# A change to a kernel

A Trainium2 kernel in raw Bass. Each change is traced through the code before it is run; then its result is given, and at the end why.

## The inputs

From the reference program:

~~~python
D_MODEL = 1024
BATCH = 1
SEQ = 256
DEPTH = 1
DEC_BATCH = 8
DEC_SEQ = 8
PAST_LEN = 2048
PAGE_SIZE = 128
W_LRU = D_MODEL
N_LRU_BLOCKS = 8
LRU_BLOCK = W_LRU // N_LRU_BLOCKS
CONV_WIDTH = 4
LRU_C = 8.0
RWKV_HEAD = 64
N_RWKV_HEADS = D_MODEL // RWKV_HEAD
W_RWKV = N_RWKV_HEADS * RWKV_HEAD
LORA_W = 64
LORA_A = 64
LORA_G = 160
RWKV_COLS = 3 * W_RWKV + LORA_W + LORA_A + LORA_G
GN_EPS = 64e-5
IN_COLS = 2 * W_LRU + RWKV_COLS + 2 * D_MODEL
N_GROUPS = 4
EXPERTS_PER_GROUP = 8
N_EXPERTS = N_GROUPS * EXPERTS_PER_GROUP
D_EXPERT = 256
TOP_K_INNER = 2
NORM_EPS = 1e-6
kernel_name = 'hawk_rwkv7_hier_moe_step'
~~~

The reference program's inputs, by name, type and shape:

~~~text
x_prompt: float32 [1, 256, 1024]
x_sample: float32 [8, 8, 1024]
state_conv: float32 [1, 8, 3, 1024]
state_lru: float32 [1, 8, 1024]
state_shift: float32 [1, 8, 3360]
state_wkv: float32 [1, 8, 16, 64, 64]
norm1: float32 [1, 1024]
w_in: float32 [1, 1024, 7456]
conv_w: float32 [1, 4, 1024]
conv_b: float32 [1, 1024]
lru_wx: float32 [1, 8, 128, 128]
lru_bx: float32 [1, 1024]
lru_wa: float32 [1, 8, 128, 128]
lru_ba: float32 [1, 1024]
lru_a_param: float32 [1, 1024]
rwkv_mu: float32 [1, 3360]
rwkv_w0: float32 [1, 1024]
rwkv_w2: float32 [1, 64, 1024]
rwkv_a0: float32 [1, 1024]
rwkv_a2: float32 [1, 64, 1024]
rwkv_g2: float32 [1, 160, 1024]
rwkv_k_k: float32 [1, 1024]
rwkv_k_a: float32 [1, 1024]
rwkv_r_k: float32 [1, 16, 64]
rwkv_ln_w: float32 [1, 1024]
rwkv_ln_b: float32 [1, 1024]
w_out: float32 [1, 1024, 1024]
norm2: float32 [1, 1024]
router_group: float32 [1, 1024, 4]
router_group_b: float32 [1, 4]
router_expert: float32 [1, 1024, 32]
router_expert_b: float32 [1, 32]
exp_gate: float32 [1, 32, 1024, 256]
exp_up: float32 [1, 32, 1024, 256]
exp_down: float32 [1, 32, 256, 1024]
final_norm: float32 [1024]
~~~

## The kernel

This version passes the check below. Parts that the changes do not touch are left out, as marked.

~~~python
from contextlib import ExitStack
import concourse.bass as bass
from concourse import mybir
F32 = mybir.dt.float32
I32 = mybir.dt.int32
U32 = mybir.dt.uint32
ALU = mybir.AluOpType
ACT = mybir.ActivationFunctionType
AX = mybir.AxisListType
P = 128
D = 1024
KC = D // P
NPROMPT = 256
NB, TB = 8, 8
NSAMPLE = NB * TB
N = NPROMPT + NSAMPLE
TILES = [(0, 128), (128, 128), (256, 64)]
HEAD = 64
PAIRS = 8
CH = 64
NCH = NPROMPT // CH
RWKV = 3 * D + 64 + 64 + 160
NMU = 27
GN_EPS = 64e-5
EPS = 1e-6
E_M05 = 0.6065306597126334
NG, NE_G, NE, DE = 4, 8, 32, 256
CAP = 64
NOV = (2 * N) // (CAP + 1)
ROWS = (NE + NOV) * CAP
COL = {"lx": 0, "ly": D, "r": 2 * D, "k": 3 * D, "v": 4 * D, "gl": 2 * D + RWKV, "gr": 3 * D + RWKV}
NEXT = ("zw", "r", "za", "k", "v", "ss", "lx")
TURN = [("ly", "a"), ("bon", "a"), ("zw", "a"), ("za", "a"), ("r", "a"), ("k", "a"), ("v", "a"), ("gl", "a"),
        ("gx", "a"), ("ga", "a"), ("ss", "d"), ("g", "d"), ("gr", "a"), ("mean", "d"), ("lx", "a"), ("var", "a")]
class Products:
    def __init__(self, order, before):
        self.names, self.engines = [n for n, _ in order], [e for _, e in order]
        self.order, self.before = order, [x[1] for x in before]
    def bank(self, name):
        return (len(self.before) + self.names.index(name)) % 2
    def made(self, i, name):
        return i * len(TURN) + (len(self.before) + self.names.index(name) + 1)
    def taken(self, i, j):
        e = self.engines[j]
        return e, i * sum(x == e for _, x in TURN) + (self.before.count(e) + self.engines[:j + 1].count(e))
AHEAD = Products([(n, dict(TURN)[n]) for n in ("r", "zw", "za", "k", "v", "ss", "lx")], [])
FULL = Products(TURN, AHEAD.order)
LAST = Products([x for x in TURN if x[0] not in NEXT], AHEAD.order)
VEC = {"conv_w": 0, "conv_b": 32, "lru_bx": 40, "lru_ba": 48, "a_param": 56, "w0": 64, "a0": 72,
       "k_k": 80, "k_a": 88, "r_k": 96, "ln_w": 104, "ln_b": 112, "norm1": 120}
CONST = {}
# ... lines 52 to 57 left out
NCONST = _at
NFIRST = CONST["blk"][0]
def make_consts():
# ... lines 61 to 64 left out
    def put(name, a):
        c[:a.shape[0], CONST[name][0]:CONST[name][0] + a.shape[1]] = a
    put("ident", (r == q) * 1.0)
    put("blk", (r // HEAD == q // HEAD) * 1.0)
    put("blkmean", (r // HEAD == q // HEAD) / HEAD)
    r6, q6 = r % CH, q[:, :CH]
    put("maskp", np.concatenate([r6 < q6, r6 <= q6], 1) * 1.0)
    same6 = r6 // TB == q6 // TB
    put("masks", np.concatenate([same6 & (r6 < q6), same6 & (r6 <= q6)], 1) * 1.0)
    lev = []
    for k in range(6):
        m = 1 << k
        lev.append((r6 // (2 * m) == q6 // (2 * m)) & (r6 // m % 2 == 1) & (q6 // m % 2 == 0))
    put("lev", np.concatenate(lev, 1) * 1.0)
    t = np.arange(N)
    start = np.where(t < NPROMPT, t % CH == 0, t % TB == 0)
    put("m0", np.tile(1.0 - start, (P, 1)))
    put("m1", np.tile(start * 1.0, (P, 1)))
    put("tri", (r < q) * 1.0)
    put("ones", np.ones((P, P)))
    put("bm", (r6 // TB == np.arange(8)[None]) * 1.0)
    put("i64", (r6 == q6) * 1.0)
    put("e64", np.tile(np.arange(NE) * CAP, (P, 1)))
    put("g4", np.tile(NG - np.arange(NG), (P, 1)))
    put("g8", np.tile(NE_G - np.arange(NE_G), (P, 1)))
    put("j9", np.tile(np.arange(NOV), (P, 1)))
    put("misc", np.tile([[-0.5 * E_M05, GN_EPS, EPS, 1.0]], (P, 1)))
# ... lines 92 to 94 left out
    def __init__(self, eng, sem, i=0, per=0, before=0):
        self.eng, self.sem, self.base, self.n = eng, sem, (i * per + before if per else 0), 0
    def go(self, ins):
        ins.then_inc(self.sem, 1)
        self.n += 1
    def wait(self):
        self.eng.wait_ge(self.sem, self.base + self.n)
    def step(self, ins):
        self.go(ins)
        self.wait()
DVE_AHEAD = 30
DVE_LRU, DVE_TAIL = 4, 5
DVE_PER = 53
def hawk_rwkv7_moe(nc, a, o):
    ctx = ExitStack()
    with ctx:
        def sb(name, shape, dt=F32):
            return ctx.enter_context(nc.sbuf_tensor(name, shape, dt))
        sems = {}
        def S(name):
            if name not in sems:
                sems[name] = ctx.enter_context(nc.semaphore("s_" + name))
            return sems[name]
        bank = [ctx.enter_context(nc.psum_tensor(f"bank{j}", [P, 512], F32)) for j in range(8)]
        consts = sb("consts_sb", [P, NCONST])
        def C(name):
            return consts[:, CONST[name][0]:CONST[name][1]]
        ident, blk = C("ident"), C("blk")
        lev = C("lev").rearrange("p (k t) -> p k t", k=6)
# ... lines 124 to 128 left out
        half = sb("half", [P, 32])
# ... lines 130 to 133 left out
        w2a2 = sb("w2a2", [P, P])
# ... lines 135 to 149 left out
        def part(*shape):
            n = 1
            for x in shape:
                n *= x
            v = wkv[:, at[0]:at[0] + n]
            at[0] += n
            names = "abcd"[:len(shape)]
            return v.rearrange(f"p ({' '.join(names)}) -> p {' '.join(names)}", **dict(zip(names, shape))) if len(shape) > 1 else v
# ... lines 158 to 172 left out
        am = scratch[:, 0:1280].rearrange("p (u e x c) -> p u e x c", u=5, e=2, x=2)
        Y, Yd = part(5, CH), part(4, 2, CH)
        X, W, AK = part(5, CH), part(5, CH), part(5, CH)
        TM = part(960)
        UV = part(10, HEAD)
        Sst = part(NCH, P)
        bk = vecs[:, 13 * N:15 * N].rearrange("p (u x c) -> p u x c", u=5, x=2)
        def chunks(ap):
            return ap.rearrange("p (u c) -> p u c", c=CH)
        def BK(u, e):
            j, h = u // 2, u % 2
            c = 768 + HEAD * e if u == 4 else 384 * j + 128 * e + HEAD * h
            return TM[:, c:c + HEAD]
        def TA(u):
            c = 896 if u == 4 else 384 * (u // 2) + 256 + HEAD * (u % 2)
            return TM[:, c:c + HEAD]
        def UVs(u, e):
            return 8 + e if u == 4 else 4 * (u // 2) + 2 * e + u % 2
        def at64(e):
            return slice(64 * e, 64 * e + 64)
        def place(u, e):
            return (at64(e), slice(256, N)) if u == 4 else (at64(u % 2), slice(CH * (2 * (u // 2) + e), CH * (2 * (u // 2) + e) + CH))
# ... lines 195 to 230 left out
        OH = [sb("OH1", [P, 3, NG, NE_G]), sb("OH2", [P, 3, NG, NE_G])]
# ... lines 232 to 242 left out
        xn2d = nc.dram_tensor("xn2d", (N, D), F32, kind="Internal").ap()
        tab = nc.dram_tensor("tab", (ROWS, 1), F32, kind="Internal").ap()
        ybuf = nc.dram_tensor("ybuf", (ROWS, D), F32, kind="Internal").ap()
# ... lines 246 to 248 left out
        def vcol(name, i, j=0):
            return vT[:, bass.ds(i + (VEC[name] + j), 1)]
        def tpbank(L, name):
            return bank[L.bank(name)][:, 0:N]
        def tp_ready(eng, L, i, name):
            eng.wait_ge(S("tp"), L.made(i, name))
        def taken(eng, L, i, name):
            e, n = L.taken(i, L.names.index(name))
            eng.wait_ge(S("taken_" + e), n)
        def seq(ap, at, pad, a0, a1):
            return ap[:, at:at + NB * (pad + TB)].rearrange("p (b t) -> p b t", b=NB)[:, :, a0:a1]
        def s88(ap):
            return ap.rearrange("p (b t) -> p b t", b=NB)
        w_in = a["w_in"][0].rearrange("(k p) n -> p k n", p=P)
        @block.sync
        def _(sp):
            for t in range(2):
                sp.dma_start(xt[:, t, :], a["x_prompt"][0, t * P:t * P + P, :]).then_inc(S("x_in"), 16)
            sp.dma_start(xt[0:64, 2, :], a["x_sample"].rearrange("b t d -> (b t) d")).then_inc(S("x_in"), 16)
            sp.dma_start(shrows, a["state_shift"][0]).then_inc(S("st_in"), 16)
            sp.dma_start(strows[0:24, :], a["state_conv"].rearrange("o b j d -> (o b j) d")).then_inc(S("st_in"), 16)
            sp.dma_start(strows[24:32, :], a["state_lru"][0]).then_inc(S("st_in"), 16)
            sp.dma_start(wbuf["lx"][:], w_in[:, :, 5 * D:5 * D + 128]).then_inc(S("w_lx"), 16)
            sp.dma_start(wbuf["ly"][:], w_in[:, :, 5 * D + 128:5 * D + 256]).then_inc(S("w_ly"), 16)
            sp.dma_start(wbuf["gl"][:, :, 0:32], w_in[:, :, 5 * D + 256:5 * D + 288]).then_inc(S("w_gl"), 16)
            sp.dma_start(consts[:, NFIRST:], a["consts"][:, NFIRST:]).then_inc(S("const_in"), 16)
            small = ((w2a2[0:64, :], a["rwkv_w2"][0]), (w2a2[64:128, :], a["rwkv_a2"][0]))
            lora = ((g2a[:], a["rwkv_g2"][0, 0:128]), (g2b[:], a["rwkv_g2"][0, 128:160]))
            heads = a["state_wkv"][0].rearrange("(b x) (q h) v k -> h x v b q k", h=2, x=2)
            def next_loads(i, p):
                if i is not None:
                    free(i, "lx")
                for n in ("r", "k", "v", "lx"):
                    src = w_in[:, :, bass.ds(p * P + COL[n], P)]
                    if i is None and n == "lx":
                        sp.wait_ge(S("pre_mm"), 3)
                    sp.dma_start(wbuf[n][:], src).then_inc(S("w_" + n), 16)
                for dst, src in small:
                    sp.dma_start(dst, src[:, bass.ds(p * P, P)]).then_inc(S("w2a2_in"), 16)
            def free(i, n):
                if isinstance(i, int) and i == 0:
                    sp.wait_ge(S("tp"), AHEAD.made(0, n))
                else:
                    sp.wait_ge(S("tp"), FULL.made(i + -1, n))
            def own_loads(i, first):
                for n in ["ly", "gl", "gr"]:
                    src = w_in[:, :, bass.ds(i * P + COL[n], P)]
                    if not first:
                        sp.wait_ge(S("tp"), FULL.made(i + -1, n))
                    sp.dma_start(wbuf[n][:], src).then_inc(S("w_" + n), 16)
                    if n == "ly":
                        if not first:
                            sp.wait_ge(S("s0t"), i)
                        for h in range(2):
                            for x in range(2):
                                src = heads[h, x, :, :, bass.ds(i, 1), :].rearrange("v b q k -> v b (q k)")
                                sp.dma_start(s0raw[at64(x), :, HEAD * h:HEAD * h + HEAD], src).then_inc(S("s0_in"), 16)
                for j, name in enumerate(("lru_wx", "lru_wa")):
                    src = a[name][0].rearrange("n d e -> d n e")[:, bass.ds(i, 1), :].rearrange("d n e -> d (n e)")
                    sp.dma_start(wxa[:, j, :], src).then_inc(S("wxa_in"), 16)
                for dst, src in lora:
                    src = src[:, bass.ds(i * P, P)]
                    sp.dma_start(dst, src).then_inc(S("g2_in"), 16)
            next_loads(None, 0)
            own_loads(0, True)
# ... lines 314 to 325 left out
            sp.dma_start(x1[0:64, 2, :], a["x_sample"].rearrange("b t d -> (b t) d")).then_inc(S("x1_in"), 16)
            sp.dma_start(norm2b, a["norm2"].broadcast_to([P, D])).then_inc(S("x1_in"), 16)
            def gu_src(name, e):
                return a[name][0].rearrange("e (p k) f -> p e (k f)", k=KC)[:, bass.ds(e, 1), :].rearrange("p e x -> p (e x)")
            def dn_src(e):
                return a["exp_down"][0].rearrange("e (j p) d -> p e j d", p=P)[:, bass.ds(e, 1)].rearrange("p e j d -> p (e j) d")
            def weights(j, e, sem, before=None):
                if before is not None:
                    sp.wait_ge(S("gu"), before)
                for g, name in enumerate(("exp_gate", "exp_up")):
                    sp.dma_start(wgu[j][:, g].rearrange("p k f -> p (k f)"), gu_src(name, e)).then_inc(S(sem), 16)
                if before is not None:
                    sp.wait_ge(S("dn"), before)
                sp.dma_start(wdn[j], dn_src(e)).then_inc(S(sem), 16)
# ... lines 340 to 356 left out
            sp.wait_ge(S("fin0"), 1)
            sp.dma_start(fnb, a["final_norm"].rearrange("(a d) -> a d", a=1).broadcast_to([P, D])).then_inc(S("fn_in"), 16)
            for t in range(2):
                sp.wait_ge(S("y_fin"), t + 1)
# ... lines 361 to 388 left out
            def gather(j, e, sem):
                pool.indirect_dma_start(xg[j], None, xn2d, bass.IndirectOffsetOnAxis(ap=e, axis=0)).then_inc(S(sem), 16)
# ... lines 391 to 399 left out
            def carry(cell):
                nc.gpsimd.tensor_tensor(ovf[0:1, cell:cell + 1], misc[0:1, 0:1], misc[0:1, 0:1], ALU.add).then_inc(S("o_idx"), 1)
# ... lines 402 to 418 left out
        def _(pe):
# ... lines 420 to 447 left out
            def room(L, i, name):
                j = L.names.index(name) - 2
                if j < 0 and L is not AHEAD:
                    L, i = (AHEAD, 0) if isinstance(i, int) and i == 0 else (FULL, i + -1)
                    j += len(L.names)
                if j >= 0:
                    e, n = L.taken(i, j)
                    pe.wait_ge(S("taken_" + e), n)
            def proj(L, i, name, p, k0=0, k1=KC, needs=None):
                if k0 == 0:
                    room(L, i, name)
                    pe.wait_ge(S("w_" + name), p * 16 + (32 if name in ("lx", "ly", "gl") else 16))
                for k in range(k0, k1):
                    if needs and k == k1 - 1:
                        needs()
                    q = mm(tpbank(L, name), wbuf[name][:, k, :], xnT[:, k, :], start=(k == 0), stop=(k == KC - 1))
                if k1 == KC:
                    q.then_inc(S("tp"), 1)
            def single(L, i, name, lhsT, rhs):
                room(L, i, name)
                mm(tpbank(L, name), lhsT, rhs, start=True, stop=True).then_inc(S("tp"), 1)
            def zw(L, i, p):
                pe.wait_ge(S("lw"), 1)
                pe.wait_ge(S("w2a2_in"), p * 32 + 32)
                single(L, i, "zw", w2a2[0:64, :], lw[0:64, 0, :])
            def za(L, i):
                single(L, i, "za", w2a2[64:128, :], lw[64:128, 0, :])
            def ss(L, i, p):
                pe.wait_ge(S("kk2"), p + 1)
                single(L, i, "ss", blk, kk2[:])
            def turned(out, top, x, unit):
                return mm(out, x, unit, start=True, stop=True) if top else tr(out, x, unit)
            def turn(i, first, last):
                L = LAST if last else FULL
# ... lines 482 to 485 left out
                def own(u, part):
                    e = 1 if part else 0
                    b = bank[2 + u % 2] if u < 4 else bank[7 if e else 4]
                    rows, cols = place(u, e)
                    c, n = 256 * (u // 2) + 128 * e if u < 4 else 0, cols.start // CH
                    if part == 0:
                        return mm(b[:, c:c + 128], bk[rows, n].rearrange("p x c -> p (x c)"), ar[rows, 0:2, cols], start=True, stop=True)
                    x = part - 1
                    return mm(b[at64(1 - x), c:c + 128], bk[rows, n, x], ar[rows, 0:2, cols], start=True, stop=True)
                for j in range(2):
                    for part in range(3):
                        for u in (2 * j, 2 * j + 1):
                            q = own(u, part)
                            if j == 1 and part == 2:
                                q.then_inc(S("big"), 1)
                for part in range(3):
                    q = own(4, part)
                q.then_inc(S("big"), 1)
                pe.wait_ge(S("rkk"), i + 1)
                single(L, i, "bon", blk, rkk[:])
                for j in range(2):
                    b, c0 = bank[5 + j], 128 * j
                    if not last:
                        if j == 0:
                            zw(L, i, i + 1)
                        else:
                            za(L, i)
                    for e in range(2):
                        cols = slice(c0 + CH * e, c0 + CH * e + CH)
                        turned(b[at64(e), 128 * e:128 * e + 128], e, bk[:, 2 * j + e, 0], ident)
                        turned(b[at64(1 - e), 128 * e:128 * e + 128], 1 - e, bk[:, 2 * j + e, 1], ident)
                        turned(b[at64(1 - e), 384:512], 1 - e, vm[:, cols], ident)
                    tr(b[:, 256:384], ar[:, 0, c0:c0 + 128], ident).then_inc(S("tm_ps"), 1)
                pe.wait_ge(S("am"), i * 3 + 3)
                for h in range(2):
                    unit = ident[:, at64(h)]
                    mm(bank[7][at64(h), 64 * h:64 * h + 64], bk[:, 4, 0], unit, start=True, stop=True)
                    mm(bank[7][at64(1 - h), 64 * h:64 * h + 64], bk[:, 4, 1], unit, start=True, stop=True)
                    mm(bank[7][at64(h), 128:192], ar[:, 0, 256:N], unit, start=True, stop=True)
# ... lines 525 to 528 left out
                    q = tr(bank[4][:, 128 * b:128 * b + 128], s0raw[:, b, :], ident)
                q.then_inc(S("s0t"), 1)
                def ahead(n, half, needs):
                    if n == "gl":
                        proj(L, i, n, i, 4 * half, 4 * half + 4, needs)
                    elif not last:
                        proj(L, i, n, i + 1, 4 * half, 4 * half + 4, needs)
                    else:
                        needs()
                def w_needs(k):
                    pe.wait_ge(S("lvX"), i * 5 + k)
                def x_needs(k):
                    pe.wait_ge(S("lvW"), i * 6 + k + 1)
                    if k < 5:
                        pe.wait_ge(S("lvY"), i * 6 + k)
                def level_w(k):
                    for u in range(5 if k < 3 else 4):
                        for e in range(2):
                            q = mm(bank[2][at64(e), 64 * u:64 * u + 64], am[at64(e), u, e, 0, :], X[at64(e), u, :] if k else C("i64")[at64(e), :],
                                   start=True, stop=True)
                    q.then_inc(S("lvA"), 1)
                def level_x(k):
                    for u in range(5 if k < 3 else 4):
                        for e in range(2):
                            q = mm(bank[3][at64(e), 64 * u:64 * u + 64], Y[at64(e), u, :], W[at64(e), u, :], start=True, stop=True)
                    q.then_inc(S("lvB"), 1)
                def akv_needs():
                    pe.wait_ge(S("tm"), i * 3 + 3)
                    w_needs(1)
                level_w(0)
                ahead("r", 0, akv_needs)
                for u in range(5):
                    for e in range(2):
                        q = mm(bank[5][at64(e), 64 * u:64 * u + 64], am[at64(1 - e), u, e, 0, :], UV[at64(1 - e), UVs(u, e), :],
                               start=True, stop=True)
                q.then_inc(S("akv"), 1)
                for k, n in ((1, "r"), (2, "k"), (3, "v"), (4, "gl")):
                    if k > 1:
                        ahead(n, 0, lambda: w_needs(k))
                    level_w(k)
                    ahead(n, 1, lambda: x_needs(k))
                    level_x(k)
# ... lines 571 to 581 left out
                mm(tpbank(L, "g"), g2a[:], lw[:, 1, :], start=True, stop=False)
                mm(tpbank(L, "g"), g2b[:], lw[0:32, 2, :], start=False, stop=True).then_inc(S("tp"), 1)
                for u in range(4):
                    for e in range(2):
                        q = mm(bank[3][at64(e), 64 * u:64 * u + 64], W[at64(e), u, :], Y[at64(e), u, :], start=True, stop=True)
                q.then_inc(S("lvB"), 1)
                room(L, i, "gr")
                pe.wait_ge(S("w_gr"), i * 16 + 16)
                def gate(k0, needs=None):
                    for k in range(k0, k0 + 2):
                        if needs and k == k0 + 1:
                            needs()
                        q = mm(tpbank(L, "gr"), wbuf["gr"][:, k, :], xnT[:, k, :], start=(k == 0), stop=(k == KC - 1))
                    if k0 == KC - 2:
                        q.then_inc(S("tp"), 1)
                def u_needs():
                    pe.wait_ge(S("akv_c"), i + 1)
                    pe.wait_ge(S("lvY"), i * 6 + 6)
                gate(0, u_needs)
                for u in range(5):
# ... lines 602 to 650 left out
                def lx(k0, k1):
                    for k in range(k0, k1):
                        q = mm(tpbank(L, "lx"), wbuf["lx"][:, k, :], xnT[:, k, :], start=(k == 0), stop=(k == KC - 1))
                    return q
# ... lines 655 to 674 left out
            def sample(b, i):
                for h in range(2):
                    c = slice(64 * h, 64 * h + 64)
                    q = mm(bank[7][c, 16 * b:16 * b + 16], s0T[c, b, :], ar[c, 1:3, 256 + TB * b:256 + TB * b + TB],
                           start=False, stop=True, skip_group_check=True)
                return q
# ... lines 681 to 706 left out
            def x2(t):
                n = TILES[t][1]
                pe.wait_ge(S("xn2"), t + 1)
                for j in range(2):
                    if t:
                        pe.wait_ge(S("xn2T"), 2 * t + j - 1)
                    for c in range(4):
                        d = (4 * j + c) * P
                        q = tr(bank[0 if j else 7][:, c * P:c * P + n], xn2[0:n, t, d:d + P], ident[0:n, 0:n])
                    q.then_inc(S("x2T_ps"), 1)
# ... lines 717 to 755 left out
            def T(b, src):
                for k in range(KC):
                    q = tr(b[:, CAP * k:CAP * k + CAP], src[:, k:D:KC], ident[0:CAP, 0:CAP])
                return q
            def GU(b, xT, w):
                for k in range(KC):
                    for f in range(2):
                        q = mm(b[64 * f:64 * f + 64, 0:256], xT[:, k, :], w[:, :, k, 128 * f:128 * f + 128],
                               start=(k == 0), stop=(k == KC - 1))
                return q
            def DN(b, w):
                for j in range(2):
                    for d in range(2):
                        q = mm(b[64 * d:64 * d + 64, :], hT[:, 64 * j:64 * j + 64], w[:, j, 512 * d:512 * d + 512],
                               start=(j == 0), stop=(j == 1))
                return q
# ... lines 772 to 820 left out
        def _(act):
            A = nc.scalar.activation
            act.dma_start(consts[:, 0:NFIRST], a["consts"][:, 0:NFIRST]).then_inc(S("first_in"), 16)
            for name, key in (("norm1", "norm1"), ("conv_w", "conv_w"), ("conv_b", "conv_b"), ("lru_bx", "lru_bx"),
# ... lines 825 to 832 left out
                else:
                    src = src.rearrange("o (c p) -> (o c) p", p=P)
                act.dma_start(vrows[VEC[name]:VEC[name] + n, :], src).then_inc(S("vec_in"), 16)
            act.wait_ge(S("zeroed"), 1)
            act.dma_start(murows[0:26, :], a["rwkv_mu"][0, 0:26 * P].rearrange("(c p) -> c p", p=P)).then_inc(S("st_in"), 16)
# ... lines 838 to 844 left out
            for t, (_, n) in enumerate(TILES):
                A(rowst[0:n, 3 + t:4 + t], rowst[0:n, t:t + 1], ACT.Sqrt, bias=misc[0:n, 2:3], scale=1.0 / D).then_inc(S("rms"), 1)
            act.wait_ge(S("vecc"), 1)
            A(lst[:, 0, :], vT[:, VEC["a_param"]:VEC["a_param"] + 8], ACT.Abs).then_inc(S("lsa"), 1)
            act.wait_ge(S("lsa"), 1)
            A(lst[:, 1, :], lst[:, 0, :], ACT.Exp, scale=-1.0).then_inc(S("lsa"), 1)
            act.wait_ge(S("lsa"), 2)
            A(lst[:, 2, :], lst[:, 1, :], ACT.Ln, bias=misc[:, 3:4]).then_inc(S("lsa"), 1)
            for j, (n, w) in enumerate((("r", 128), ("k", 128), ("v", 32))):
                act.wait_ge(S("pre_mm"), j + 1)
# ... lines 855 to 859 left out
            A(lw[:, 1, :], lw[:, 1, :], ACT.Tanh, scale=0.5)
            A(lw[0:32, 2, :], lw[0:32, 2, :], ACT.Tanh, scale=0.5).then_inc(S("lwt"), 1)
            def evac_pad(L, i, name, buf, pad):
                tp_ready(act, L, i, name)
                A(buf[:, pad:pad + 256], tpbank(L, name)[:, 0:256], ACT.Copy)
                A(seq(buf, pad + 256, pad, pad, pad + TB), s88(tpbank(L, name)[:, 256:N]), ACT.Copy).then_inc(S("taken_a"), 1)
            def evac_mix(L, i, p, n):
                act.wait_ge(S("mixed"), p * 3 + (1 + "rkv".index(n)))
                evac_pad(L, i, n, pad1[n], 1)
            def decay(L, i, p):
                if L is AHEAD:
                    tp_ready(act, L, i, "zw")
                    act.wait_ge(S("dve_pre"), 11)
                    A(tw[:], tpbank(L, "zw"), ACT.Tanh, bias=half[:, bass.ds(p, 1)], scale=0.5).then_inc(S("taken_a"), 1)
                taken(act, L, i, "zw")
                if L is not AHEAD:
                    act.wait_ge(S("ops"), i + 1)
                A(dec[:], tw[:], ACT.Exp, bias=misc[:, 0:1], scale=-0.5 * E_M05).then_inc(S("dec"), 1)
            def rate(L, i, p):
                tp_ready(act, L, i, "za")
                A(ta[:], tpbank(L, "za"), ACT.Tanh, bias=half[:, bass.ds(p + 8, 1)], scale=0.5).then_inc(S("taken_a"), 1)
            def key(p):
                act.wait_ge(S("mixed"), p * 3 + 5)
                A(kk2[:], km[:], ACT.Square, scale=vT[:, bass.ds(p + VEC["k_k"], 1)]).then_inc(S("kk2"), 1)
            def norm(L, i):
                taken(act, L, i, "ss")
                A(nrm[:], nrm[:], ACT.Sqrt).then_inc(S("nrm"), 1)
            def turn(i, first, last):
                L = LAST if last else FULL
                if not first:
                    act.wait_ge(S("supd"), i)
                tp_ready(act, L, i, "ly")
                A(ysq[:], tpbank(L, "ly"), ACT.Square)
                A(ysb[:], tpbank(L, "ly"), ACT.Copy).then_inc(S("taken_a"), 1)
                tp_ready(act, L, i, "bon")
                A(kk2[:], tpbank(L, "bon"), ACT.Copy).then_inc(S("taken_a"), 1)
                for j in range(2):
                    if not last:
                        if j == 0:
                            tp_ready(act, L, i, "zw")
                            A(tw[:], tpbank(L, "zw"), ACT.Tanh, bias=half[:, bass.ds(i + 1, 1)], scale=0.5).then_inc(S("taken_a"), 1)
                        else:
                            rate(L, i, i + 1)
                    b = bank[5 + j]
                    act.wait_ge(S("tm_ps"), i * 3 + (j + 1))
                    A(TM[:, 384 * j:384 * j + 384], b[:, 0:384], ACT.Copy)
                    for e in range(2):
                        q = A(UV[at64(1 - e), 4 * j + 2 * e:4 * j + 2 * e + 2, :],
                              b[at64(1 - e), 384:512].rearrange("p (h v) -> p h v", h=2), ACT.Copy)
                    q.then_inc(S("tm"), 1)
                act.wait_ge(S("tm_ps"), i * 3 + 3)
                A(TM[:, 768:960], bank[7][:, 0:192], ACT.Copy)
                for h in range(2):
                    q = A(UV[at64(1 - h), 8 + h, :], bank[7][at64(1 - h), 192:256], ACT.Copy)
                q.then_inc(S("tm"), 1)
# ... lines 915 to 920 left out
                act.wait_ge(S("u_gelu"), i + 1)
                A(tu[:], tu[:], ACT.Tanh, scale=0.7978845608028654).then_inc(S("tu"), 1)
                if not last:
                    evac_mix(L, i, i + 1, "r")
# ... lines 925 to 927 left out
                tp_ready(act, L, i, "gl")
                A(tgl[:], tpbank(L, "gl"), ACT.Tanh, scale=0.5).then_inc(S("taken_a"), 1)
                tp_ready(act, L, i, "gx")
                A(tgx[:], tpbank(L, "gx"), ACT.Tanh, bias=half[:, bass.ds(i + 16, 1)], scale=0.5).then_inc(S("taken_a"), 1)
                tp_ready(act, L, i, "ga")
                A(tga[:], tpbank(L, "ga"), ACT.Tanh, bias=half[:, bass.ds(i + 24, 1)], scale=0.5).then_inc(S("taken_a"), 1)
                taken(act, L, i, "ga")
                A(la[:], tga[:], ACT.Exp, bias=ls4[:, bass.ds(i, 1)], scale=ls4[:, bass.ds(i, 1)])
                A(lth[:], tga[:], ACT.Tanh, bias=ls4[:, bass.ds(i, 1)], scale=ls4[:, bass.ds(i, 1)]).then_inc(S("la"), 1)
                def u_copy(c):
                    j, e = c // 2, c % 2
                    act.wait_ge(S("u_ps"), i * NCH + c + 1)
                    A(UV[at64(e), 4 * j + 2 * e:4 * j + 2 * e + 2, :],
                      bank[6][at64(e), 128 * j:128 * j + 128].rearrange("p (h v) -> p h v", h=2), ACT.Copy).then_inc(S("uv"), 1)
# ... lines 942 to 956 left out
                tp_ready(act, L, i, "gr")
                A(tgr[:], tpbank(L, "gr"), ACT.Tanh, scale=0.5).then_inc(S("taken_a"), 1)
                act.wait_ge(S("m2"), i + 1)
                A(lm[:], lm[:], ACT.Sqrt).then_inc(S("lm"), 1)
# ... lines 961 to 972 left out
                tp_ready(act, L, i, "var")
                A(gns[:], tpbank(L, "var"), ACT.Sqrt, bias=misc[:, 1:2]).then_inc(S("taken_a"), 1)
                A(warm[:], misc[:, 3:4], ACT.Tanh)
                act.wait_ge(S("sout"), i + 1)
# ... lines 977 to 994 left out
            def root(t, k, ready):
                n = TILES[t][1]
                act.wait_ge(S(ready), t + 1)
                A(xn2[0:n, t, :], x1[0:n, t, :], ACT.Square, accum_out=rowst[0:n, t:t + 1]).then_inc(S("sumsq"), 1)
                act.wait_ge(S("sumsq"), 3 * k + t + 1)
                A(rowst[0:n, 3 + t:4 + t], rowst[0:n, t:t + 1], ACT.Sqrt, bias=misc[0:n, 2:3], scale=1.0 / D).then_inc(S("rms"), 1)
            def cols(t):
                t0, n = TILES[t]
                for j in range(2):
                    act.wait_ge(S("x2T_ps"), 2 * t + j + 1)
                    A(xn2T[:, 4 * j:4 * j + 4, t0:t0 + n],
                      bank[0 if j else 7][:].rearrange("p (c t) -> p c t", c=4)[:, :, 0:n], ACT.Copy).then_inc(S("xn2T"), 1)
                act.dma_start(xn2d[t0:t0 + n, :], xn2[0:n, t, :]).then_inc(S("xn2d"), 16)
# ... lines 1008 to 1036 left out
            def yout(e, b):
                for d in range(2):
                    act.dma_start(yrows[:, bass.ds(e, 1), 512 * d:512 * d + 512].rearrange("s e d -> s (e d)"),
                                  ye[64 * d:64 * d + 64, b, :]).then_inc(S(f"y_out{b}"), 16)
            def xcols(b):
                A(xgT[:, b], bank[b][:].rearrange("p (k s) -> p k s", k=KC), ACT.Copy).then_inc(S("gT"), 1)
# ... lines 1043 to 1084 left out
        def _(dve):
            TT, TS, STT, CP = nc.vector.tensor_tensor, nc.vector.tensor_scalar, nc.vector.scalar_tensor_tensor, nc.vector.tensor_copy
            MS = nc.vector.memset
            MUL, ADD, SUB, MAX, MIN = ALU.mult, ALU.add, ALU.subtract, ALU.max, ALU.min
# ... lines 1089 to 1143 left out
            def mixed(ch, L, i, p, n, out):
                taken(dve, L, i, n)
                mix(ch, pad1[n], P, p + 8 * "rkv".index(n), out[:], "mixed")
                dve.wait_ge(S("mixed"), p * 3 + (4 + "rkv".index(n)))
            def key(ch, p):
                ch.go(TS(kk[:], km[:], vcol("k_k", p), None, MUL))
            def decays(ch, p):
                dve.wait_ge(S("dec"), p + 1)
                ch.step(TT(wsh[:, 1:N], dec[:, 0:N - 1], C("m0")[:, 1:N], MUL))
                ch.step(nc.vector.tensor_tensor_scan(ex[:], wsh[:], C("m1"), 0.0, MUL, ADD))
                ch.step(TT(rD[:], ex[:], dec[:], MUL))
                ch.step(nc.vector.reciprocal(rD[:], rD[:]))
            def rates(ch, L, i, p):
                taken(dve, L, i, "za")
                ch.step(TS(ta[:], ta[:], 0.5, 0.5, MUL, ADD))
                ch.step(TS(kp[:], ta[:], 1.0, vcol("k_a", p), SUB, MUL))
                ch.step(STT(kp[:], kp[:], 1.0, km[:], ADD, MUL))
                STT(rkk[:], rm[:], vcol("r_k", p), kp[:], MUL, MUL).then_inc(S("rkk"), 1)
            def scaled(ch):
                ch.go(TT(bk[:, :, 1], chunks(kp[:]), chunks(rD[:]), MUL))
                ch.go(TT(ta[:], ta[:], rD[:], MUL))
            def norm2(L, i):
                tp_ready(dve, L, i, "ss")
                TS(nrm[:], tpbank(L, "ss"), 1e-24, None, MAX).then_inc(S("taken_d"), 1)
            def operands(ch, p, part):
                if part == 0:
                    dve.wait_ge(S("nrm"), p + 1)
                    ch.step(nc.vector.reciprocal(nrm[:], nrm[:]))
                    return
                ch.step(TT(kk[:], kk[:], nrm[:], MUL))
                ch.go(STT(ar[:, 0, :], kk[:], -1.0, ex[:], MUL, MUL))
                ch.step(TT(bk[:, :, 0], chunks(kk[:]), chunks(ta[:]), MUL))
            def totals(ch):
                ch.step(TT(Dc[:], ex[:], dec[:], MUL))
                TT(ar[:, 1, :], rm[:], Dc[:], MUL).then_inc(S("ops"), 1)
            def lru_end(L, i, p):
                ch = Chain(dve, S("dve_lru"), p, DVE_LRU)
                step = ch.step
                step(nc.vector.tensor_tensor_scan(hbuf[:], la[:], tgx[:], 0.0, MUL, ADD))
                ch.go(CP(lastL[:, bass.ds(p, 1), 27:36], hbuf[:, None, 255:N:TB]))
                step(STT(lruo[:], tu[:], 0.25, hbuf[:], MUL, MUL))
                taken(dve, L, i, "gl")
                step(STT(lruo[:], tgl[:], 1.0, lruo[:], ADD, MUL))
                assert ch.n == DVE_LRU, ch.n
# ... lines 1188 to 1200 left out
            def turn(i, first, last):
                L = LAST if last else FULL
# ... lines 1203 to 1209 left out
                for h in range(2):
                    dve.wait_ge(S("big"), i * 3 + h + 1)
                    TT(am[:, h:4:2].rearrange("p j e x c -> p j e (x c)"), bank[2 + h][:].rearrange("p (j e c) -> p j e c", j=2, e=2),
                       C("maskp")[:, None, None, :].broadcast_to([P, 2, 2, 128]), MUL).then_inc(S("am"), 1)
                dve.wait_ge(S("big"), i * 3 + 3)
                for e in range(2):
                    q = TT(am[:, 4, e].rearrange("p x c -> p (x c)"), bank[7 if e else 4][:, 0:128], C("masks"), MUL)
                    if e == 0:
                        go(q)
                q.then_inc(S("am"), 1)
                dve.wait_ge(S("am"), i * 3 + 3)
                ch.wait()
                taken(dve, L, i, "ly")
                step(TS(ysq[:], ysq[:], 0.044715, 1.0, MUL, ADD))
                TT(tu[:], ysq[:], ysb[:], MUL).then_inc(S("u_gelu"), 1)
                taken(dve, L, i, "bon")
                go(TT(bon[:], kk2[:], vm[:], MUL))
                def level_w(k):
                    n = 5 if k < 3 else 4
                    dve.wait_ge(S("lvA"), i * 6 + k + 1)
                    TT(W[:, 0:n, :], bank[2][:, 0:64 * n].rearrange("p (u c) -> p u c", c=CH),
                       lev[:, k, None, :].broadcast_to([P, n, CH]), MUL).then_inc(S("lvW"), 1)
                def level_x(k):
                    n = 5 if k < 3 else 4
                    if k:
                        dve.wait_ge(S("lvB"), i * 5 + k)
                        TT(X[:, 0:n, :], X[:, 0:n, :], bank[3][:, 0:64 * n].rearrange("p (u c) -> p u c", c=CH), ADD).then_inc(S("lvX"), 1)
                    else:
                        dve.wait_ge(S("lvW"), i * 6 + 1)
                        TT(X[:], W[:], C("i64")[:, None, :].broadcast_to([P, 5, CH]), ADD).then_inc(S("lvX"), 1)
                    dve.wait_ge(S("lvX"), i * 5 + k + 1)
                    nc.vector.transpose(Y[:, 0:n, :], X[:, 0:n, :]).then_inc(S("lvY"), 1)
                level_w(0)
                level_x(0)
                taken(dve, L0, i0, "lx")
                go(CP(seq(pad3, 259, 3, 0, 3), cvT[:, bass.ds(i, 1), 0:24].rearrange("p o (b j) -> p (o b) j", j=3)))
                go(CP(lastL[:, bass.ds(i, 1), 0:3], pad3[:, None, 256:259]))
                step(CP(lastL[:, bass.ds(i, 1), 3:27].rearrange("p o (b j) -> p (o b) j", j=3), seq(pad3, 259, 3, 8, 11)))
                step(TS(cacc[:, 0:344], pad3[:, 0:344], vcol("conv_w", i), vcol("conv_b", i), MUL, ADD))
                level_w(1)
                for j in (1, 2):
                    step(STT(cacc[:, 0:344], pad3[:, j:344 + j], vcol("conv_w", i, 8 * j), cacc[:, 0:344], MUL, ADD))
                go(STT(xc[:, 0:256], pad3[:, 3:259], vcol("conv_w", i, 24), cacc[:, 0:256], MUL, ADD))
                STT(s88(xc[:, 256:N]), seq(pad3, 259, 3, 3, 11), vcol("conv_w", i, 24), seq(cacc, 259, 3, 0, 8), MUL, ADD)\
                    .then_inc(S("xc"), 1)
                level_x(1)
# ... lines 1256 to 1274 left out
                step(STT(tgx[:], tgx[:], 1.0, xc[:], ADD, MUL))
                dve.wait_ge(S("lvB"), i * 5 + 5)
                if first:
                    dve.wait_ge(S("blank"), 1)
                for e in range(2):
                    q = TT(Yd[at64(e), :, e, :], Y[at64(e), 0:4, :], bank[3][at64(e), 0:256].rearrange("p (u c) -> p u c", c=CH), ADD)
                q.then_inc(S("lvY"), 1)
                if not last:
                    mixed(ch, L, i, i + 1, "v", vm)
                def state(c):
                    dve.wait_ge(S("st_ps"), i * NCH + c + 1)
                    STT(Sst[:, c, :], bank[5][:, 128 * c:128 * c + 128], Dc[:, CH * c + CH - 1:CH * c + CH], blk, MUL, MUL)                        .then_inc(S("state"), 1)
                state(0)
                dve.wait_ge(S("la"), i + 1)
# ... lines 1289 to 1311 left out
                tp_ready(dve, L, i, "g")
                STT(gg[:], tgr[:], 1.0, tpbank(L, "g"), ADD, MUL).then_inc(S("taken_d"), 1)
                if not last:
                    operands(ch, i + 1, 0)
                dve.wait_ge(S("su"), i + 1)
                step(TT(s1T[:], s0T[:], bank[2][:].rearrange("p (b v) -> p b v", b=NB), ADD))
                TT(s1T[:], s1T[:], Dc[:, 256 + TB - 1:N:TB, None].broadcast_to([P, NB, 64]), MUL).then_inc(S("supd"), 1)
                tp_ready(dve, L, i, "mean")
                dve.wait_ge(S("yT"), i + 1)
                TT(yc[:], yT[:], tpbank(L, "mean"), SUB).then_inc(S("taken_d"), 1)
                if not last:
                    operands(ch, i + 1, 1)
# ... lines 1324 to 1354 left out
            EQ, GE, GT, LE = ALU.is_equal, ALU.is_ge, ALU.is_gt, ALU.is_le
            RED = nc.vector.tensor_reduce
            ob = [bank[j] for j in (0, 3, 4, 6, 2)]
            dve.wait_ge(S("x1_in"), 48)
            def scale(t, gains, sem):
                n = TILES[t][1]
                step(nc.vector.reciprocal(rowst[0:n, 6 + t:7 + t], rowst[0:n, 3 + t:4 + t]))
                dst = xn2 if sem == "xn2" else x1
                STT(dst[0:n, t, :], x1[0:n, t, :], rowst[0:n, 6 + t:7 + t], gains[0:n, :], MUL, MUL).then_inc(S(sem), 1)
# ... lines 1364 to 1378 left out
            def col(j):
                return r1[:, :, j:j + 1]
            def first_max(x, m, pref, cnd, out, n):
                step(RED(col(m), x, AX.X, MAX))
                step(TT(cnd, x, col(m).broadcast_to([P, 3, n]), EQ))
                step(TT(cnd, cnd, pref[:, None, :].broadcast_to([P, 3, n]), MUL))
                step(RED(col(m + 10), cnd, AX.X, MAX))
                step(TT(out, cnd, col(m + 10).broadcast_to([P, 3, n]), EQ))
# ... lines 1387 to 1418 left out
            OH_S = le[:].rearrange("p t e g -> p t (e g)")
# ... lines 1420 to 1438 left out
            def outputs(i, j, first):
                dve.wait_ge(S("dn"), i * 4 + (j + 1))
                if not (first and j < 2):
                    dve.wait_ge(S(f"y_out{j % 2}"), i * 64 + 32 * (j // 2))
                CP(ye[:, j % 2, :], bank[6 + j % 2][:]).then_inc(S("ye"), 1)
            def experts(i, first):
                for j in range(4):
                    dve.wait_ge(S("th"), i * 4 + (j + 1))
                    STT(th, th, 1.0, bank[2 + j % 2][:, 0:128], ADD, MUL).then_inc(S("thg"), 1)
                    dve.wait_ge(S("thg"), i * 4 + (j + 1))
                    if not (first and j == 0):
                        dve.wait_ge(S("hT_ps"), i * 4 + j)
                    STT(hh, th, 0.5, bank[2 + j % 2][:, 128:256], MUL, MUL).then_inc(S("h"), 1)
                    if j:
                        outputs(i, j - 1, first)
                    elif not first:
                        outputs(i + -1, 3, False)
# ... lines 1456 to 1471 left out
            def combine(t):
                n = TILES[t][1]
                dve.wait_ge(S(f"ya{t}"), 32)
                step(STT(x1[0:n, t, :], ya[0][0:n, t, :], r1[0:n, t, 8:9], x1[0:n, t, :], MUL, ADD))
                STT(x1[0:n, t, :], ya[1][0:n, t, :], r1[0:n, t, 9:10], x1[0:n, t, :], MUL, ADD).then_inc(S("x2r"), 1)
# ... lines 1477 to 1484 left out
_INS = ['x_prompt', 'x_sample', 'state_conv', 'state_lru', 'state_shift', 'state_wkv', 'norm1', 'w_in', 'conv_w', 'conv_b',
# ... lines 1486 to 1488 left out
_OUTS = [("y_p", (1, 256, 1024)), ("y_s", (8, 8, 1024)), ("conv_p", (1, 1, 3, 1024)), ("lru_p", (1, 1, 1024)),
         ("shift_p", (1, 1, 3360)), ("wkv_p", (1, 1, 16, 64, 64)), ("conv_s", (1, 8, 3, 1024)), ("lru_s", (1, 8, 1024)),
         ("shift_s", (1, 8, 3360)), ("wkv_s", (1, 8, 16, 64, 64))]
def kernel(**inputs):
# ... lines 1493 to 1501 left out
    for name, x in given.items():
        arrays[f"in_{name}"] = x
        ins[name] = nc.dram_tensor(f"in_{name}", x.shape, _mybir.dt.from_np(x.dtype), kind="ExternalInput").ap()
    for name, shape in _OUTS:
        outs[name] = nc.dram_tensor(f"out_{name}", shape, _mybir.dt.float32, kind="ExternalOutput").ap()
# ... lines 1507 to 1510 left out
~~~

## The check

Each version is built for the chip and then run in the instruction-level simulator with its race detector on. The run must end, and the outputs must be finite and agree with the reference within bounds. A version can fail by a data race, a semaphore race, a deadlock, NaN or inf, wrong values, a read of memory that it has not written, or a refusal by the build. The simulator fills memory that was never written with NaN and refuses most reads of bytes that still belong to an earlier tile.

## Change 1, to the kernel above

~~~diff
--- before.py
+++ after.py
@@ -75,6 +75,7 @@
     for k in range(6):
         m = 1 << k
         lev.append((r6 // (2 * m) == q6 // (2 * m)) & (r6 // m % 2 == 1) & (q6 // m % 2 == 0))
+    lev[0] = (r6 // 2 == q6 // 2) & (r6 < q6)
     put("lev", np.concatenate(lev, 1) * 1.0)
     t = np.arange(N)
     start = np.where(t < NPROMPT, t % CH == 0, t % TB == 0)
@@ -104,7 +105,7 @@
         self.wait()
 DVE_AHEAD = 30
 DVE_LRU, DVE_TAIL = 4, 5
-DVE_PER = 53
+DVE_PER = 55
 def hawk_rwkv7_moe(nc, a, o):
     ctx = ExitStack()
     with ctx:
@@ -276,6 +277,8 @@
             lora = ((g2a[:], a["rwkv_g2"][0, 0:128]), (g2b[:], a["rwkv_g2"][0, 128:160]))
             heads = a["state_wkv"][0].rearrange("(b x) (q h) v k -> h x v b q k", h=2, x=2)
             def next_loads(i, p):
+                for dst, src in small:
+                    sp.dma_start(dst, src[:, bass.ds(p * P, P)]).then_inc(S("w2a2_in"), 16)
                 if i is not None:
                     free(i, "lx")
                 for n in ("r", "k", "v", "lx"):
@@ -283,8 +286,6 @@
                     if i is None and n == "lx":
                         sp.wait_ge(S("pre_mm"), 3)
                     sp.dma_start(wbuf[n][:], src).then_inc(S("w_" + n), 16)
-                for dst, src in small:
-                    sp.dma_start(dst, src[:, bass.ds(p * P, P)]).then_inc(S("w2a2_in"), 16)
             def free(i, n):
                 if isinstance(i, int) and i == 0:
                     sp.wait_ge(S("tp"), AHEAD.made(0, n))
@@ -505,11 +506,9 @@
                 single(L, i, "bon", blk, rkk[:])
                 for j in range(2):
                     b, c0 = bank[5 + j], 128 * j
-                    if not last:
-                        if j == 0:
-                            zw(L, i, i + 1)
-                        else:
-                            za(L, i)
+                    if j and not last:
+                        zw(L, i, i + 1)
+                        za(L, i)
                     for e in range(2):
                         cols = slice(c0 + CH * e, c0 + CH * e + CH)
                         turned(b[at64(e), 128 * e:128 * e + 128], e, bk[:, 2 * j + e, 0], ident)
@@ -538,14 +537,13 @@
                 def w_needs(k):
                     pe.wait_ge(S("lvX"), i * 5 + k)
                 def x_needs(k):
-                    pe.wait_ge(S("lvW"), i * 6 + k + 1)
+                    pe.wait_ge(S("lvW"), i * 5 + k)
                     if k < 5:
                         pe.wait_ge(S("lvY"), i * 6 + k)
                 def level_w(k):
                     for u in range(5 if k < 3 else 4):
                         for e in range(2):
-                            q = mm(bank[2][at64(e), 64 * u:64 * u + 64], am[at64(e), u, e, 0, :], X[at64(e), u, :] if k else C("i64")[at64(e), :],
-                                   start=True, stop=True)
+                            q = mm(bank[2][at64(e), 64 * u:64 * u + 64], am[at64(e), u, e, 0, :], X[at64(e), u, :], start=True, stop=True)
                     q.then_inc(S("lvA"), 1)
                 def level_x(k):
                     for u in range(5 if k < 3 else 4):
@@ -555,7 +553,6 @@
                 def akv_needs():
                     pe.wait_ge(S("tm"), i * 3 + 3)
                     w_needs(1)
-                level_w(0)
                 ahead("r", 0, akv_needs)
                 for u in range(5):
                     for e in range(2):
@@ -894,12 +891,10 @@
                 tp_ready(act, L, i, "bon")
                 A(kk2[:], tpbank(L, "bon"), ACT.Copy).then_inc(S("taken_a"), 1)
                 for j in range(2):
-                    if not last:
-                        if j == 0:
-                            tp_ready(act, L, i, "zw")
-                            A(tw[:], tpbank(L, "zw"), ACT.Tanh, bias=half[:, bass.ds(i + 1, 1)], scale=0.5).then_inc(S("taken_a"), 1)
-                        else:
-                            rate(L, i, i + 1)
+                    if j and not last:
+                        tp_ready(act, L, i, "zw")
+                        A(tw[:], tpbank(L, "zw"), ACT.Tanh, bias=half[:, bass.ds(i + 1, 1)], scale=0.5).then_inc(S("taken_a"), 1)
+                        rate(L, i, i + 1)
                     b = bank[5 + j]
                     act.wait_ge(S("tm_ps"), i * 3 + (j + 1))
                     A(TM[:, 384 * j:384 * j + 384], b[:, 0:384], ACT.Copy)
@@ -1219,6 +1214,14 @@
                 q.then_inc(S("am"), 1)
                 dve.wait_ge(S("am"), i * 3 + 3)
                 ch.wait()
+                for e in range(2):
+                    q = TT(Y[at64(e), :, :], am[at64(e), :, e, 0, :], lev[at64(e), 0, None, :].broadcast_to([64, 5, CH]), MUL)
+                    if e == 0:
+                        go(q)
+                step(q)
+                TT(Y[:], Y[:], C("i64")[:, None, :].broadcast_to([P, 5, CH]), ADD).then_inc(S("lvY"), 1)
+                dve.wait_ge(S("lvY"), i * 6 + 1)
+                nc.vector.transpose(X[:], Y[:]).then_inc(S("lvX"), 1)
                 taken(dve, L, i, "ly")
                 step(TS(ysq[:], ysq[:], 0.044715, 1.0, MUL, ADD))
                 TT(tu[:], ysq[:], ysb[:], MUL).then_inc(S("u_gelu"), 1)
@@ -1226,21 +1229,15 @@
                 go(TT(bon[:], kk2[:], vm[:], MUL))
                 def level_w(k):
                     n = 5 if k < 3 else 4
-                    dve.wait_ge(S("lvA"), i * 6 + k + 1)
+                    dve.wait_ge(S("lvA"), i * 5 + k)
                     TT(W[:, 0:n, :], bank[2][:, 0:64 * n].rearrange("p (u c) -> p u c", c=CH),
                        lev[:, k, None, :].broadcast_to([P, n, CH]), MUL).then_inc(S("lvW"), 1)
                 def level_x(k):
                     n = 5 if k < 3 else 4
-                    if k:
-                        dve.wait_ge(S("lvB"), i * 5 + k)
-                        TT(X[:, 0:n, :], X[:, 0:n, :], bank[3][:, 0:64 * n].rearrange("p (u c) -> p u c", c=CH), ADD).then_inc(S("lvX"), 1)
-                    else:
-                        dve.wait_ge(S("lvW"), i * 6 + 1)
-                        TT(X[:], W[:], C("i64")[:, None, :].broadcast_to([P, 5, CH]), ADD).then_inc(S("lvX"), 1)
+                    dve.wait_ge(S("lvB"), i * 5 + k)
+                    TT(X[:, 0:n, :], X[:, 0:n, :], bank[3][:, 0:64 * n].rearrange("p (u c) -> p u c", c=CH), ADD).then_inc(S("lvX"), 1)
                     dve.wait_ge(S("lvX"), i * 5 + k + 1)
                     nc.vector.transpose(Y[:, 0:n, :], X[:, 0:n, :]).then_inc(S("lvY"), 1)
-                level_w(0)
-                level_x(0)
                 taken(dve, L0, i0, "lx")
                 go(CP(seq(pad3, 259, 3, 0, 3), cvT[:, bass.ds(i, 1), 0:24].rearrange("p o (b j) -> p (o b) j", j=3)))
                 go(CP(lastL[:, bass.ds(i, 1), 0:3], pad3[:, None, 256:259]))
~~~

### Trace

1. The hunks in order:
 - `make_consts`: `lev[0]` becomes the upper pair mask `r6 < q6` within a pair.
 - `DVE_PER` goes from 53 to 55.
 - `next_loads`: the two `small` loads into `w2a2` (`w2a2_in`) move ahead of `free(i, "lx")` and the four `wbuf` loads.
 - PE `turn`: `zw` and `za` both run at j=1.
 - PE levels: the `lvW` wait becomes `i * 5 + k`, `level_w` always uses X, and `level_w(0)` is removed.
 - ACT `turn`: the `tw` and `ta` evacuations both run at j=1.
 - DVE: a new block builds Y from `am`, adds the identity and transposes into X.
 - DVE levels: the `lvA` wait becomes `i * 5 + k`, and levels 0 are removed.

2. Mask and values. Old level 0 computed `am.T @ I`, masked to row odd and column even within a pair, plus I. The new Y is `am` masked to row even and column odd, plus I, which is the transpose of the old X. X is then `transpose(Y)`. The VectorE transpose works in 32x32 blocks. Every nonzero lies in a 2x2 diagonal pair, and each 64-row group's diagonal 32-blocks sit on 32-aligned places, so the block transpose is the full transpose. The off-diagonal blocks are zero. Row group e uses `am[at64(e), :, e, 0, :]`, the same operand that `level_w` reads. The values agree.

3. Are the new operands legal? `lev[at64(e), 0, None, :]` broadcasts to [64, 5, 64], and `am` gives [64, 5, 64]. Both SBUF inputs start at partition 0 or both at 64, so they share a quadrant, as does the output. Legal.

4. Counts per turn.
 - The new block makes one `go` and one `step`, two increments, so 53 + 2 = 55.
 - `lvY`: 1 (new) + 4 (`level_x` 1..4) + 1 (Yd) = 6, matching `i * 6`.
 - `lvX`: 1 + 4 = 5.
 - `lvA`: levels 1..5 give 5, and the DVE waits for `i * 5 + k`. For i=0 k=1 that is 1, for i=3 k=2 it is 17, and for i=7 k=5 it is 40 = 8·5.
 - `lvW`: 5 per turn, with PE waiting for `i * 5 + k`.
 - `lvB`: four `level_x` plus the W·Y product make 5, unchanged.
 Lines 571 to 581, where level 5 is issued, are left out. The helpers printed support k=5 with these bases.

5. Order inside the new block. Are Y's two halves complete before the identity add? The second is `step(q)`, which waits for both increments. The transpose follows `dve.wait_ge(S("lvY"), i * 6 + 1)`, so Y has landed. The `am` reads follow the `am` wait at `i * 3 + 3`.

6. Could writing Y and X this early overwrite operands that the previous turn's PE still reads? The DVE has passed `big >= i*3+3`. That increment is on a matmul of this turn, and the Trainium skill's TensorE page says matmuls complete in program order, so the previous turn's reads are over. PE's first new X read is behind `w_needs(1)` in `akv_needs`, called even on the last turn through `needs()`. `level_x(1)` on PE waits `lvY >= i*6+1`, the new Y.

7. Removed waits. `lvA >= i*6+1` and `lvW >= i*6+1` went with the level 0 work. W is first written in `level_w(1)` after `lvA >= i*5+1`, behind every older PE read of W. Bank 2 is rewritten by `level_w(1)` after PE has passed `am >= i*3+3`, when the DVE has read it. X's read-modify-write at level 1 follows `lvB`, which follows PE's `lvX` wait. No hole there.

8. `zw` move. Product order is still ly, bon, zw, za, r. `zw` needs room from `ly`, and `za` needs it from `bon`. ACT takes both before j=0. At j=0 PE raises `tm_ps` without zw, and ACT waits for it without zw. At j=1 PE runs zw, za, transposes; ACT takes tw, ta, then waits `tm_ps`. No cycle, and the taken indices keep their order.

9. `w2a2` loads, middle turn. `next_loads(i, i+1)` now overwrites the rows for p=i, read by zw/za of turn i-1. For i=4, the SP stream's `own_loads(4, False)` must pass `FULL.made(3, "gr")`, and gr comes after za in TURN. If that call precedes `next_loads(4, 5)`, the readers are done. The calling lines are left out, but the initial pair `next_loads(None, 0)`, `own_loads(0, True)` points to that alternation. This closes only on that reading.

10. `w2a2` loads, first turn. Is the same cover present for i=0? `next_loads(None, 0)` issues the p=0 pair, then r, k, v, waits `pre_mm >= 3` and issues lx. `own_loads(0, True)` has every wait under `if not first`, so none applies. Then `next_loads(0, 1)` formerly began with `free(0, "lx")`, that is `tp >= AHEAD.made(0, "lx")` = 7. AHEAD is r, zw, za, k, v, ss, lx, so 7 implies that zw (2) and za (3) had read `w2a2`. The p=1 pair now goes out ahead of that wait.

11. Follow it. PE's AHEAD `zw` waits `w2a2_in >= 32` and reads `w2a2[0:64, :]`; `za` reads `w2a2[64:128, :]`. Nothing printed on the SP stream makes the p=1 DMA wait for those reads. `pre_mm >= 3` concerns the lora products feeding `lw`, which come before zw, so it does not cover the reads. Nor does SP wait for `w2a2_in` between the p=0 and p=1 loads, so two writes of the same bytes are unordered too. The Trainium skill's DMA page says that two DMAs through the same engine or queue are not ordered, and that the completion semaphore is the order available.

12. The semaphore is hurt as well. With four increments of 16 possibly in flight, `w2a2_in >= 32` can be met by a mixture of p=0 and p=1 completions. That is a semaphore race beside the data race. The memory overlap exists as soon as the p=1 load goes out, ahead of its own increment.

13. Could a left-out line save it? Lines 314 to 325 might hold a wait ahead of `next_loads(0, 1)`, but the former code needed none, because `free` supplied it.

14. Weighing. The level 0 rewrite, its counts and the zw move all close. The fault is the first-turn `w2a2` overwrite: p=1 weights written with no order against the p=0 write or against AHEAD's zw and za. The data race should be reported ahead of the `w2a2_in` ambiguity, since it arises at the access rather than at completion. The forecast is a data race on `w2a2`, with the unseen SP lines as the main doubt.

Verdict before the run: it fails with a data race (chance of passing: 15 in 100).

### Result

The version failed with a data race.

~~~text
RaceCondition: Single-core race (core 0)
WRITE(w2a2) without proper synchronization with prior op READ(w2a2) which is PE instruction #94, but this WRITE is only synchronized with PE instructions through #85. The current op is SDMA packets on HWDGE queue of SP (qSPDynamicHW) engines 0,1,2,3,4,5,6,7,8,9,10,11,12,13,14,15 (#27 on engine 0).
Prior Instruction I-693 :  PE Matmult wait:S[s_w2a2_in]>=32 out=[dt.float32@bank1_set:[[512, 128], [1, 320]]] in=[dt.float32@wkv_set:[[6848, 64], [1, 320]], dt.float32@w2a2_set:[[128, 64], [1, 128]]] start_tensor_calc=True stop_tensor_calc=True tile_size=(64, 128) tile_position=(0, 0)  update:S[s_tp]++1
Current Instruction I-80 :  SP DMACopy out=[dt.float32@w2a2_set:[[128, 64], [1, 128]]] in=[dt.float32@in_rwkv_w2_set+128:[[1024, 64], [1, 128]]] queue=qSPDynamicHW mode=Copy oob_is_err=True cce_op=AluOpType.bypass single_packet=False ant_dge_precooked=False  update:S[s_w2a2_in]+=16
~~~

## Why change 1 failed

Another version passed the same check. Against the failing version:

~~~diff
--- before.py
+++ after.py
@@ -277,6 +277,8 @@
             lora = ((g2a[:], a["rwkv_g2"][0, 0:128]), (g2b[:], a["rwkv_g2"][0, 128:160]))
             heads = a["state_wkv"][0].rearrange("(b x) (q h) v k -> h x v b q k", h=2, x=2)
             def next_loads(i, p):
+                if i is not None:
+                    free(i, "za")
                 for dst, src in small:
                     sp.dma_start(dst, src[:, bass.ds(p * P, P)]).then_inc(S("w2a2_in"), 16)
                 if i is not None:
~~~

The change puts the two `small` copies at the head of `next_loads`, ahead of `free(i, "lx")`. In the passing kernel they stood after it, so for `i = 0` the wait `tp >= AHEAD.made(0, "lx")` = 7 protected them: product 7 comes after `zw` (2) and `za` (3), the readers of `w2a2`.

After the change the stream runs `next_loads(None, 0)`, `own_loads(0, True)` with its waits switched off, then the p = 1 copy. The source offset `in_rwkv_w2_set+128` confirms p = 1. The only late wait, `pre_mm >= 3`, precedes `zw`. The message names exactly that pair: PE #94, with `S[s_w2a2_in]>=32`, the 64 partitions of `w2a2` and output in bank1, is AHEAD's `zw`, while SP is ordered only through PE #85.

The added `free(i, "za")` waits for `tp >= 3` on the first turn and for `FULL.made(i + -1, "za")` later. Matmuls complete in program order, so both reads are over. It also places the p = 0 completion, awaited by `zw`, before the p = 1 issue. This is a cure, not a silencing.

The deciding rule comes from the code and the message. The Trainium skill's DMA page adds that the DMA engines do not wait on semaphores, and that any such wait happens on the issuing sequencer before dispatch. With no wait on the SP stream, a chip could load p = 1 weights into p = 0 products (not run).

The trace in hindsight. The cause reached is the real one. Steps 10 and 11 decided it: `AHEAD.made(0, "lx")` recounts to 7, `zw` to 2, `za` to 3, and nothing printed replaces the wait. Step 9 rested on the left-out SP lines for later turns, step 4 partly on the left-out level 5, and step 13 left a possible unseen wait; the message settles the last, since SP is ordered only through PE #85. The rewrite of level 0 and the move of `zw` are backed by the pass of the repaired version in the simulator. The second fault of steps 11 and 12, unordered p = 0 and p = 1 writes and a mixed count at `w2a2_in >= 32`, was not reported (not run); the passing version does not have it.

To carry over. When a load into a single-buffered SBUF tensor is moved ahead of a wait in the same issuing stream, find which readers that wait covered, and check the first trip separately where the other waits are conditional.
